# A change to a kernel

A Trainium2 kernel in raw Bass. Each change is traced through the code before it is run; then its result is given, and at the end why.

## The inputs

From the reference program:

~~~python
D_MODEL = 1024
BATCH = 1
SEQ = 256
DEPTH = 2
GRID_W = 64
CTX_LEN = 256
D_MIX = D_MODEL
HEAD_DIM = 64
CONV_CH = D_MIX // 4
CONV_K = 3
ATT_HEADS = D_MIX // 2 // HEAD_DIM
ATT_KV_HEADS = 2
ATT_GROUP = ATT_HEADS // ATT_KV_HEADS
WINDOW = 128
BLOCK = 128
GLA_HEADS = D_MIX // 4 // HEAD_DIM
GLA_DK = HEAD_DIM
GLA_DV = HEAD_DIM
GLA_RANK = 16
GLA_NORMALIZER = 16.0
GLA_CHUNK = 32
D_FF = ((8 * D_MODEL + 3 * 256 - 1) // (3 * 256)) * 256
N_MOD = 6
ROPE_BASE = 10000.0
EPS = 1e-6
COL_SIZES = (CONV_CH, CONV_CH, CONV_CH,
             ATT_HEADS * HEAD_DIM, ATT_KV_HEADS * HEAD_DIM, ATT_KV_HEADS * HEAD_DIM,
             GLA_HEADS * GLA_DK, GLA_HEADS * GLA_DK, GLA_HEADS * GLA_DV, GLA_HEADS * GLA_DV,
             2 * GLA_RANK)
N_IN = sum(COL_SIZES)
COL_SPLITS = tuple(int(v) for v in np.cumsum(COL_SIZES)[:-1])
N_MEM = 256
MLSTM_HEADS = 4
MLSTM_HEAD_DIM = D_MODEL // 16
MLSTM_WIDTH = MLSTM_HEADS * MLSTM_HEAD_DIM
MLSTM_CHUNK = 64
MLSTM_CONV = 4
def setup_inputs(seed=0):
    out = dict(first_inputs(seed))
    for name, value in second_inputs(seed + 1).items():
        if name != "x":
            out[name + "_2"] = value
    return out
def setup_inputs(seed=0):
    import zlib
    import numpy as np
    out = dict(_drawn_inputs(seed))
    spreads = {}
    factors = {'attn_sink': 3.886,
     'gla_norm_g': 3.989,
     'mlstm_b_i_2': 51.435,
     'conf_ln_b_2': 3.094,
     'norm_xattn_w_2': 3.54,
     'norm_final_w_2': 8.481,
     'mlstm_norm_w_2': 3.621}
    for name, (base, spread) in spreads.items():
        noise = np.random.default_rng([zlib.crc32(name.encode()), seed]).standard_normal(out[name].shape)
        drawn = base * np.exp(spread * noise) if base else spread * noise
        out[name] = __import__('jax').numpy.asarray(drawn.astype(out[name].dtype))
    for name, factor in factors.items():
        out[name] = (out[name] * factor).astype(out[name].dtype)
    return out
~~~

## The kernel

This version passes the check below. Parts that the changes do not touch are left out, as marked.

~~~python
from contextlib import ExitStack
import numpy as np
import concourse.bass as bass
from concourse import mybir
F32 = mybir.dt.float32
F32R = mybir.dt.float32r
U8 = mybir.dt.uint8
ALU = mybir.AluOpType
ACT = mybir.ActivationFunctionType
AX = mybir.AxisListType
P = 128
D = 1024
KT = D // P
T = 256
# ... lines 15 to 24 left out
AHEAD = 2
FFN_PIECES = FT + 2 * FT // 4
MOD_PIECES = 6 * D // 256
EARLY = 8
# ... lines 29 to 34 left out
    for layer in range(DEPTH):
# ... lines 36 to 38 left out
    for layer in range(DEPTH):
# ... lines 40 to 49 left out
for _name, _w in (("mean", P), ("pair", 2), ("ident", P), ("head_mean", P), ("tri", P), ("tri_r", P), ("ones", P),
# ... lines 51 to 55 left out
WINDOWS = (MOD_PIECES, 2 * MOD_PIECES - EARLY - MOD_PIECES)
# ... lines 57 to 60 left out
def stream_kinds():
    return (["mod"] * EARLY + ["split"] * FIRST_SPLITS[0] + ["mod"] * WINDOWS[0]
# ... lines 63 to 68 left out
def build(nc, A, y_out):
    with ExitStack() as ctx:
# ... lines 71 to 79 left out
        hT = sb("hT", [P, KT, 2 * T])
        h_lo = sb("h_lo", [P, KT, 2 * T], F32R, over="hT")
# ... lines 82 to 103 left out
        bank = [psum[:, i, :] for i in range(8)]
        Zt = Z[:, :].rearrange("p (f n) -> p f n", n=2 * T)
        hflat = hT[:, :, :].rearrange("p a b -> p (a b)")
        mixflat = mixT[:, :, :].rearrange("p a b -> p (a b)")
        def const(name, lo=0, hi=None):
            a, b = CONST[name]
            return cst[:, a + lo:(b if hi is None else a + hi)]
        def v(name, layer=0, lo=0, hi=None):
# ... lines 112 to 114 left out
        def sem(name):
            if name not in sems:
                sems[name] = ctx.enter_context(nc.semaphore(name))
            return sems[name]
        def await_next(e, name, n=1):
            k = seen[e.engine, name] = seen.get((e.engine, name), 0) + n
            e.wait_ge(sem(name), k)
        def base(e, name):
            return seen.get((e.engine, name), 0)
        def advance(e, name, n):
            seen[e.engine, name] = base(e, name) + n
# ... lines 126 to 150 left out
        def split_ahead(e, who, more=1, it=0, upto=None):
            wanted[who] = wanted.get(who, AHEAD) + more
            end = wanted[who] if upto is None else min(wanted[who], upto)
            for s in range(splits.get(who, 0), end):
                n = split_place(s)
                raw, hi, lo = ring[:, n % SLOTS, :], ring_hi[:, s % SPLITS, :], ring_lo[:, n % SLOTS, :]
                if who == "act":
                    e.wait_ge(sem(f"piece_in_{n % SLOTS}"), 16 * (n // SLOTS + 1) + it * (16 * LOOP // SLOTS))
                    if s >= SPLITS:
                        e.wait_ge(sem("piece_used"), split_place(s - SPLITS) + 1 + it * LOOP)
                    e.activation(hi, raw, ACT.Copy).then_inc(sem("piece_rounded"), 1)
                else:
                    e.wait_ge(sem("piece_rounded"), s + 1 + it * LOOP)
                    e.tensor_tensor(lo, raw, hi.bitcast(F32), ALU.subtract).then_inc(sem("piece_split"), 1)
            splits[who] = end
        def mm(pe, *args, last_of=None, **kw):
            ins = pe.matmul(*args, **kw)
            if last_of:
                ins.then_inc(sem(last_of), 1)
            elif stream["release"]:
                ins.then_inc(sem("piece_used"), 1)
                stream["release"] = False
            return ins
# ... lines 174 to 177 left out
        def pe_products(pe, groups, ready, who=None, late=None, at=range(4), inside=lambda k: None, before=lambda g: None):
# ... lines 179 to 181 left out
            def term(g, k):
# ... lines 183 to 185 left out
                for i, (w, a) in enumerate(((hi, 0), (hi, 1), (lo, 0))):
                    last = k == len(terms) - 1 and i == 2
                    mm(pe, bank[at[g % 4]][:, 0:n], stationary(w, a), moving(w, a), start=k == 0 and i == 0, stop=last,
                       last_of=f"product_in_{whose(g, who)}" if last else None)
                if k == len(terms) - 1 and (g + 1 == len(groups) or groups[g + 1][4] == "new"):
                    stream["release"] = True
            for g, group in enumerate(groups):
# ... lines 193 to 201 left out
                for k in range(len(group[0])):
                    if g == front - 1:
                        inside(k)
                        await_next(pe, ready)
                        for first in range(g):
                            term(first, k)
# ... lines 208 to 212 left out
        def take_products(e, me, groups, who=None, between=lambda g: None, upto=None, at=range(4)):
            for g, (_, rows_, n, evs, held) in enumerate(groups):
                if held == "new":
                    split_ahead(e, me, upto=upto)
                if whose(g, who) != me:
                    advance(e, f"product_out_{whose(g, who)}", 1)
# ... lines 219 to 238 left out
                        e.wait_ge(sem("product_out_act"), count)
# ... lines 240 to 257 left out
            return res
        def token_major(outs, first=0, lo=0, n=256, held="new"):
            res = []
            for i, out in enumerate(outs):
                t0 = (first + i) * P
                wide = 256 if lo == 0 else n
                terms = [((lambda _, p, k=k, t0=t0: h(p, k, t0, t0 + P)),
                          (lambda w, _, k=k: w[:, k * 256 + lo:k * 256 + lo + wide])) for k in range(KT)]
# ... lines 266 to 275 stand in the diff
                if k == tiles[0]:
                    await_next(pe, "squares_summed")
                else:
                    pe.wait_ge(sem("squared"), sq + k + 1)
                mm(pe, bank[b][:, n0:n1], const("mean"), hT[:, k, n0:n1], start=k == tiles[0], stop=k == tiles[-1],
                   last_of=last_of if k == tiles[-1] else None)
            advance(pe, "squared", KT)
        def act_square(act, k, n0, n1, gains=None):
            ins = act.activation(hT[:, k, n0:n1], xT[:, k, n0:n1], ACT.Square)
            if gains:
                ins = act.activation(hT[:, k, T:2 * T], xT[:, k, n0:n1], ACT.Square, scale=gains(k))
            ins.then_inc(sem("squared"), 1)
        def act_squares(act, n0, n1):
            for k in range(KT):
                act_square(act, k, n0, n1)
        def dve_sum_squares(dve, k, n0, n1, last):
            dve.wait_ge(sem("squared"), base(dve, "squared") + k + 1)
            ins = dve.tensor_tensor(hT[:, k, n0:n1], hT[:, k - 1, n0:n1], hT[:, k, n0:n1], ALU.add)
            if last:
                ins.then_inc(sem("squares_summed"), 1)
            else:
                link(dve, ins)
# ... lines 298 to 305 left out
        def dve_sum_residual(n):
            def step(dve, g):
                for k in {3: (1,), 5: (2, 3), 6: (4, 5)}.get(g, ()):
                    dve_sum_squares(dve, k, 0, n, k == 5)
                if g == KT - 1:
                    advance(dve, "squared", KT)
            return step
        def act_rms(act, b, n0, n1):
            await_next(act, "mean_square")
            rs = mixT[:, 0, n0:n1]
            link(act, act.activation(rs, bank[b][:, n0:n1], ACT.Ln, bias=EPS))
            act.activation(rs, rs, ACT.Exp, scale=-0.5).then_inc(sem("inverse_rms"), 1)
        def act_apply_tile(act, segments, k):
            await_next(act, "normed")
            for a, b, gain, shift, rs in segments:
                hi, z = a_hi[:, k, a:b], hT[:, k, a:b]
# ... lines 322 to 326 left out
        def dve_norm_tile(dve, segments, k):
            for a, b, gain, shift, rs in segments:
                ins = dve.scalar_tensor_tensor(hT[:, k, a:b], xT[:, k, a:b], gain(k), rs, ALU.mult, ALU.mult)
            ins.then_inc(sem("normed"), 1)
        def dve_rest_tile(dve, segments, k, ready):
            await_next(dve, "h_rounded")
            for a, b, gain, shift, rs in segments:
                hi, lo, z = a_hi[:, k, a:b].bitcast(F32), h_lo[:, k, a:b], hT[:, k, a:b]
                if shift is None:
                    ins = dve.tensor_tensor(lo, z, hi, ALU.subtract)
                else:
                    ins = dve.scalar_tensor_tensor(lo, z, shift(k), hi, ALU.add, ALU.subtract)
            ins.then_inc(sem(ready), 1)
# ... lines 340 to 350 stand in the diff
                if first <= g < first + KT:
                    act_apply_tile(act, [segment], g - first)
            return step
        def dve_later_half(dve, segment, first):
            def step(g):
                if first <= g < first + KT:
                    dve_norm_tile(dve, [segment], g - first)
                if first < g <= first + KT:
                    dve_rest_tile(dve, [segment], g - first - 1, "late_split")
            return step
        rs_last = hT[:, 0, T:2 * T]
        def pe_last_norm(pe, pre):
            for k in range(KT):
                if k % 2 == 0:
                    pe.wait_ge(sem("last_squared"), 4 * (pre == "o") + k // 2 + 1)
                mm(pe, bank[2][:, 0:T], const("mean"), hT[:, k, 0:T], start=k == 0, stop=k == KT - 1,
                   last_of="last_mean" if k == KT - 1 else None)
        def act_last_norm(act, pre):
            act.preload_act_table_set("natural_log")
            for b in range(4):
                act.wait_ge(sem(pre + "_x_added"), N_EXP * 4 + b + 1)
                act.activation(hT[:, 2 * b:2 * b + 2, 0:T], xT[:, 2 * b:2 * b + 2, 0:T], ACT.Square)\
# ... lines 373 to 376 left out
        def dve_last_norm(dve, pre):
            dve.wait_ge(sem("last_root"), 1 + (pre == "o"))
            for k in range(KT):
                ins = dve.scalar_tensor_tensor(hT[:, k, 0:T], xT[:, k, 0:T], v("final2", 0, k, k + 1), rs_last,
# ... lines 381 to 399 left out
        def pe_ffn(pe, run, off=0, ready="h_split", between=lambda f: None):
            def up(w, f, half, k):
                for i, (wp, ap) in enumerate(THREE):
                    last = k == KT - 1 and i == 2
                    mm(pe, ups(run)[2 * (f % 2) + half][:, 0:T], w[wp][:, k * 256 + half * P:k * 256 + (half + 1) * P],
                       h(ap, k, off, off + T), start=k == 0 and i == 0, stop=last,
                       last_of="up" if last and half else None)
# ... lines 407 to 421 left out
            for q in range(2 * FT):
# ... lines 423 to 427 left out
                for d in range(4):
                    for i, (wp, ap) in enumerate(THREE):
                        last = f == FT - 1 and i == 2
                        mm(pe, downs(run, half)[d][:, 0:T], w[wp][:, (q % 4) * 512 + d * P:(q % 4) * 512 + (d + 1) * P],
                           hid(f, ap), start=f == 0 and i == 0, stop=last, last_of="down" if last else None)
                if q % 4 == 3:
                    stream["release"] = True
        def act_ffn(act, run, off, gains=None, between=lambda f: None):
            act.preload_act_table_set("silu_and_others")
            for f in range(FT + 1):
                if f < FT:
                    split_ahead(act, "act")
# ... lines 440 to 449 left out
            for j in range(FT // 2):
                split_ahead(act, "act")
# ... lines 452 to 456 left out
        def dve_ffn(dve, run, off, gains, upto=4, n1=None, between=lambda f: None):
            n1 = off + T if n1 is None else n1
            for f in range(FT + 1):
                if f < FT:
                    split_ahead(dve, "dve")
# ... lines 462 to 469 left out
            for j in range(FT // 2):
                split_ahead(dve, "dve")
                if j == FT // 4 + 1:
                    for k in range(1, 4):
                        dve_sum_squares(dve, k, off, n1, k + 1 == upto)
# ... lines 475 to 481 left out
            for k in range(4, upto):
                dve_sum_squares(dve, k, off, n1, k + 1 == upto)
            advance(dve, "squared", KT)
        BUF, TURN, MIX = 3, 2, 3
        def s_buf(pair, i, e):
            b = 2 * (i % BUF) + e
            return hflat[:, b * 514:(b + 1) * 514] if pair["sinks"] else hT[:, b, 0:T]
# ... lines 489 to 495 left out
        def pe_attention(pe, pairs, between=lambda i: None):
# ... lines 497 to 499 left out
            for i in range(n + MIX):
                if i < n:
# ... lines 502 to 506 left out
                    for j in range(len(p["scores"][0])):
                        for e in range(2):
                            l, r, m = p["scores"][e][j]
                            last = j == len(p["scores"][0]) - 1
                            mm(pe, bank[(6 if p["apart"] else 0) + e][:, 0:m], l, r, start=j == 0, stop=last,
                               last_of=("decays_in" if p["apart"] else "scores") if last else None)
                    if i >= 1 and p["apart"]:
                        pe.wait_ge(sem("scores_read"), s_rd + 2 * i)
                    for e in range(2 if p["apart"] else 0):
                        l, r = p["apart"][e]
                        mm(pe, bank[e][:, 0:p["nk"]], l, r, start=True, stop=True, last_of="scores")
                if 0 <= i - TURN < n:
# ... lines 519 to 521 left out
                    for e in range(2):
                        pe.wait_ge(sem("probs"), p_rdy + 2 * j + e + 1)
                        for b in range(p["nk"] // P):
                            ins = pe.transpose(bank[2 + e][:, b * P:(b + 1) * P],
                                               s_buf(p, j, e)[:, b * P:(b + 1) * P], const("ident"))
                        ins.then_inc(sem("turned"), 1)
                if i >= MIX:
# ... lines 529 to 536 left out
                    for b, e in turns:
                        rows_, at = p["place"][e]
                        mm(pe, bank[4 + j % 2][rows_, at], p["v"][e][b], pt_buf(p, j, e)[:, b * P:(b + 1) * P],
                           start=b == 0, stop=b == nb - 1, last_of="mixed" if (b, e) == turns[-1] else None)
                between(i)
            advance(pe, "scores_read", 2 * n)
            advance(pe, "probs", 2 * n)
            advance(pe, "probs_turned", 2 * n)
            advance(pe, "heads_out", n)
            advance(pe, "neg_max", n)
        def act_attention(act, pairs, between=lambda i: None):
# ... lines 548 to 580 left out
            advance(act, "neg_max", n)
            advance(act, "turned", 2 * n)
            advance(act, "mixed", n)
            if pairs[0]["sinks"]:
                advance(act, "sink_put", 2 * n)
        def dve_attention(dve, pairs, between=lambda i: None):
# ... lines 587 to 629 left out
            advance(dve, "scores", 2 * n)
            advance(dve, "exps", 2 * n)
            advance(dve, "turned", 2 * n)
        def pool_sinks(pool, pairs, after):
# ... lines 634 to 642 left out
            advance(pool, "turned", 2 * len(pairs))
# ... lines 644 to 673 left out
        def pe_mod_piece(pe, m):
# ... lines 675 to 677 left out
            for k in range(KT):
                q = slice(k % 4 * 32, k % 4 * 32 + 32)
                mm(pe, bank[6 + m % 2][q, 0:256], c_mat[:, k, :], w[:, k * 256:(k + 1) * 256], start=k < 4, stop=k >= 4,
                   last_of="mod_sums" if k == KT - 1 else None)
            stream["release"] = True
        rows_m = mixflat[:, 3072:4096].rearrange("p (m n) -> p m n", m=4)
        def mod_row(m):
            for ms in (range(EARLY), *IN_HEADS):
# ... lines 686 to 688 left out
        def act_mod_rows(act, m):
            act.wait_ge(sem("mod_sums"), m + 1)
            act.activation(mod_row(m), bank[6 + m % 2][:, 0:256], ACT.Copy).then_inc(sem("mod_rows"), 1)
        def pe_mod_columns(pe, ms):
            pe.wait_ge(sem("mod_rows"), ms.stop)
            for m in ms:
                for j in range(2):
                    mm(pe, bank[7][:, 256 + 4 * m + 2 * j:258 + 4 * m + 2 * j], mod_row(m)[:, j * P:(j + 1) * P],
                       const("pair"), start=True, stop=True, last_of="mod_columns" if m == ms.stop - 1 and j == 1 else None)
        def dve_mod_take(dve, first, n):
            layer, p = divmod(first, MOD_PIECES)
            link(dve, dve.tensor_tensor(modT[:, layer, 2 * p:2 * (p + n), :],
                                        bank[7][:, 256 + 4 * first:256 + 4 * (first + n)].rearrange("p (j s) -> p j s", s=2),
# ... lines 702 to 711 left out
        IN_HEADS = (range(EARLY, EARLY + 12), range(MOD_PIECES + EARLY, MOD_PIECES + EARLY + 4))
        IN_LEVELS = (range(IN_HEADS[0].stop, MOD_PIECES + EARLY), range(IN_HEADS[1].stop, 2 * MOD_PIECES))
        def pe_first(pe):
# ... lines 715 to 720 left out
            for m in range(4, EARLY):
                pe_mod_piece(pe, m)
            pe_mod_columns(pe, range(EARLY))
        def act_first(act):
            act.wait_ge(sem("c_in"), 16)
            act.wait_ge(sem("c_cleared"), 1)
            act.activation(c_mat[:, :, 0:2], c_in[:, :].rearrange("p (k s) -> p k s", s=2), ACT.Silu)\
               .then_inc(sem("c_ready"), 1)
            act_mod_rows(act, 0)
# ... lines 730 to 744 stand in the diff
                if i < n:
                    pe_mod_piece(pe, IN_HEADS[layer][i])
            return step
        def act_mod_heads(act, layer):
            def step(i):
                if 0 < i <= len(IN_HEADS[layer]):
                    act_mod_rows(act, IN_HEADS[layer][i - 1])
# ... lines 752 to 754 left out
        def b1_segment(layer, which, s):
            return (s * T, (s + 1) * T, (lambda k: a1[:, layer, which, k, s:s + 1]),
                    (lambda k: modT[:, layer, 24 * which + k, s:s + 1]), mixT[:, 0, s * T:(s + 1) * T])
# ... lines 758 to 760 left out
        def pe_in_steps(pe, layer):
            def step(g):
                if g == GATES_IN:
                    pe_gla_gates(pe, layer)
                if g == TURNS:
                    pe.wait_ge(sem("neg_abs"), 2 * layer + 2)
                    for j in range(5):
                        mm(pe, bank[4 + j // 2][:, j % 2 * T:(j % 2 + 1) * T], const("rot"), Zt[:, 6 + j, 0:T],
                           start=True, stop=True, last_of="rotated")
                    for t in range(4):
                        ins = pe.transpose(bank[7][:, t * P:(t + 1) * P], Zt[:, 18, t * P:(t + 1) * P], const("ident"))
# ... lines 772 to 793 left out
                    dve.wait_ge(sem("product_out_act"), in_outs[layer] + 3)
# ... lines 795 to 802 left out
        def dve_rope(dve):
            await_next(dve, "rotated", 5)
            for j in range(5):
                z, t = Zt[:, 6 + j, 0:T], TURNED[:, j, :]
                dve.tensor_tensor(t, bank[4 + j // 2][:, j % 2 * T:(j % 2 + 1) * T], const("sin"), ALU.mult)\
                   .then_inc(sem("rotated_read"), 1)
                link(dve, dve.tensor_tensor(z, z, const("cos"), ALU.mult))
# ... lines 810 to 823 left out
        def b1_pairs(layer):
            pairs = []
            for s in range(2 if layer == 0 else 1):
                for t in range(4):
                    for q in range(TT):
# ... lines 829 to 831 left out
                        if s == 0:
                            mask = const("masks", 0, 512) if q == 1 else const("masks", 384, 896)
                        else:
                            mask = const("masks", 128, 384)
# ... lines 836 to 857 left out
        def pe_gla_gates(pe, layer):
            for t in range(4):
                for d in range(2):
                    ps = bank[4 + 2 * d + t // 2][:, (t % 2) * 256:(t % 2 + 1) * 256]
                    at = slice(32 * d, 32 * d + 17)
                    mm(pe, ps, lr_ones[at, t * P:(t + 1) * P], gate_w[at, layer, :], start=True, stop=True,
                       last_of="gates" if t % 2 else None)
        def pe_gla_decays(pe):
            for half in range(2):
                await_next(pe, "log_gates")
                for d in range(2):
                    for c in range(2):
                        for t in (2 * half, 2 * half + 1):
                            mm(pe, bank[4 + 2 * d + c][:, t * P:(t + 1) * P],
                               gG[:, t, d * 256 + c * P:d * 256 + (c + 1) * P],
                               const("tri" if d == 0 else "tri_r"), start=True, stop=True,
                               last_of="decays" if t == 3 else None)
# ... lines 875 to 910 left out
        def pe_gla_levels(pe, layer):
            tiles = range(4 if layer == 0 else 2)
            rd = base(pe, "gram_read")
            for t in tiles:
                if t == 3:
                    pe.wait_ge(sem("gram_read"), rd + 1)
                for h in range(4):
                    r = slice((h % 2) * HD, (h % 2 + 1) * HD)
                    mm(pe, gram(t, h), GK[r, h // 2, t * P:(t + 1) * P],
                       GQ[r, h // 2, t * P:(t + 1) * P], start=True, stop=True,
                       last_of="grams" if h == 3 else None)
            nt = len(tiles)
            pe_mod_columns(pe, IN_HEADS[layer])
            for l in range(LEVELS):
                await_next(pe, "level")
                for t in tiles:
# ... lines 927 to 930 left out
                    for h in range(4):
                        r = slice((h % 2) * HD, (h % 2 + 1) * HD)
                        at = slice(t * P, (t + 1) * P)
                        mm(pe, gram(t, h), keys_at[r, h // 2, at], queries_at[r, h // 2, at], start=True, stop=True,
                           last_of="grams" if h == 3 else None)
# ... lines 936 to 939 left out
            advance(pe, "gram_read", nt * (1 + LEVELS))
            pe.wait_ge(sem("gram_read"), base(pe, "gram_read"))
        HEAD_COLUMNS = (2, 2 + len(IN_LEVELS[0]) // 2 + 1)
        def act_gla_levels(act, layer):
            n = 2 * T if layer == 0 else T
            for l in range(LEVELS):
# ... lines 946 to 949 left out
                for m in in_level(layer, l - 1) if l else ():
                    act_mod_rows(act, m)
# ... lines 952 to 966 left out
        def dve_gla_levels(dve, layer):
# ... lines 968 to 990 left out
            for t in range(nt):
                dve.wait_ge(sem("grams"), gr + t + 1)
                eye = const("ident").unsqueeze(1).to_broadcast([P, 2, P])
# ... lines 994 to 1012 left out
            advance(dve, "grams", nt * (1 + LEVELS))
            advance(dve, "gram_read", nt * (1 + LEVELS))
# ... lines 1015 to 1018 left out
            first, end = batch(layer)
            await_next(dve, "mod_columns", len(IN_LEVELS[layer]) // 2 + 1)
            if layer == 0:
                dve_mod_take(dve, first, MOD_PIECES - first)
                first = MOD_PIECES
            dve_mod_take(dve, first, end - first)
# ... lines 1025 to 1028 left out
        def pe_gla_out(pe, layer):
            outs = (0, 1, 2, 3) if layer == 0 else (0, 1)
            def turn(b):
                await_next(pe, "keys_decayed")
                for j in (2 * b, 2 * b + 1):
                    d, t = STEPS[j]
                    for c in range(2):
                        ins = pe.transpose(kv(j)[:, c * P:(c + 1) * P], gK[:, d, c, KEY_TILES[d].index(t), :],
                                           const("ident"))
                ins.then_inc(sem("keys_turned"), 1)
            def within(ts):
                for t in ts:
                    for h in range(4):
                        mm(pe, gO[(h % 2) * HD:(h % 2 + 1) * HD, h // 2, t, :],
                           tok[:, t * 384 + P + h * HD:t * 384 + P + (h + 1) * HD], gA[:, t, h, :],
                           start=t % 2 == 0 and h < 2, stop=False, skip_group_check=True)
            def step(b):
                await_next(pe, "keys_copied")
                for j in (2 * b, 2 * b + 1):
                    t = STEPS[j][1]
                    for c in range(2):
                        mm(pe, kv(j)[:, c * P:(c + 1) * P], gKt[:, j, c * P:(c + 1) * P],
                           tok[:, t * 384 + P + c * P:t * 384 + P + (c + 1) * P], start=True, stop=True,
                           last_of="state_step" if j % 2 and c == 1 else None)
# ... lines 1053 to 1061 left out
            first = base(pe, "state_first")
            own = base(pe, "state")
            uses = [(i, d) for i in range(3) for d in range(2) if ORDER[d][i + 1] in outs]
            for i, d in uses:
                t = ORDER[d][i + 1]
                if i == 0:
                    pe.wait_ge(sem("state_first"), first + d + 1)
# ... lines 1069 to 1112 left out
        def pe_head_means(pe, layer):
            n = 2 * T if layer == 0 else T
            for c in range(2):
                await_next(pe, "gla_squared")
                mm(pe, bank[5 + c][:, 0:n], const("head_mean"), gSq[:, c, 0:n], start=True, stop=True,
                   last_of="gla_mean_square")
# ... lines 1119 to 1201 left out
        def pe_mixer(pe, layer):
            def step(g):
                if g == CONV:
                    w = whole_slot(pe)
                    pe.wait_ge(sem("shifted"), 256 * (layer + 1))
                    for c in range(2):
                        for m in range(8):
                            for q in range(4):
                                at = ((c * 4 + q) * 8 + m) * 32
                                mm(pe, bank[5][32 * q:32 * q + 32, c * T:(c + 1) * T], w[:, at:at + 32],
                                   CPS[:, c, q, 4 * m:4 * m + T], start=m == 0, stop=m == 7,
                                   last_of="conv_sums" if m == 7 and q == 3 else None)
# ... lines 1214 to 1219 left out
                if g == MEANS:
                    await_next(pe, "conv_out", 2)
                    for c in range(2):
                        mm(pe, bank[6][:, 0:T], const("mean"), z2(6 + c), start=c == 0, stop=c == 1,
                           last_of="ln_mean" if c == 1 else None)
                if g == VARS:
                    for c in range(2):
                        await_next(pe, "ln_squared")
                        mm(pe, bank[7][:, 0:T], const("mean"), z2(8 + c), start=c == 0, stop=c == 1,
                           last_of="ln_var" if c == 1 else None)
# ... lines 1230 to 1276 left out
                    dve.wait_ge(sem("product_out_act"), act_outs[layer] + 3 + c)
# ... lines 1278 to 1286 left out
                    dve.wait_ge(sem("product_out_act"), act_outs[layer] + 8)
# ... lines 1288 to 1484 left out
        def pe_router(pe):
            for t in range(2):
                for k in range(KT):
                    out = bank[4 + 2 * t + k // 4][:, (k % 4) * P:(k % 4 + 1) * P]
                    for part in range(2):
                        mm(pe, out, h(part, k, t * P, (t + 1) * P).bitcast(F32), const("ident"), start=part == 0,
                           stop=part == 1, last_of="h_turned" if part == 1 and k % 4 == 3 else None)
            await_next(pe, "choices")
            mm(pe, bank[0][:, 0:N_EXP], const("tri"), RK[:, 0, :], start=True, stop=True)
            for b, last in ((1, "tri"), (2, "ones")):
                mm(pe, bank[b][:, 0:N_EXP], const("ones"), RK[:, 0, :], start=True, stop=False)
                mm(pe, bank[b][:, 0:N_EXP], const(last), RK[:, 1, :], start=False, stop=True,
                   last_of="choice_counts" if b == 2 else None)
            phase_end(pe)
        PAIRS = FT // 2
        def pe_scatter(pe, pre, s, i, blocks):
            pe.wait_ge(sem(pre + "_y_copied"), s * 2 + 2)
            for b in blocks:
                if b >= 2:
                    pe.wait_ge(sem(pre + "_x_added"), s * 4 + b - 1)
                for c in range(2):
                    d = 2 * b + c
                    mm(pe, bank[6 + b % 2][:, c * T:(c + 1) * T], y_e[:, d * P:(d + 1) * P], place_w[1 - i],
                       start=True, stop=True, last_of=pre + "_scattered" if c == 1 else None)
# ... lines 1509 to 1514 left out
        def pe_gather(pe, pre, r, pair):
            pe.wait_ge(sem(pre + "_selected"), r + 1)
            for k in range(KT if pair else 0):
                for t in range(2):
                    mm(pe, g_sums[k // 4][:, k % 4 * T:(k % 4 + 1) * T], g_tok[t][:, k * P:(k + 1) * P],
                       select[:, t, :, :].rearrange("p u n -> p (u n)"), start=t == 0, stop=False)
                for t in range(2):
                    mm(pe, g_sums[k // 4][:, k % 4 * T:(k % 4 + 1) * T], g_tok[2 + t][:, k * P:(k + 1) * P],
                       select[:, t, :, :].rearrange("p u n -> p (u n)"), start=False, stop=t == 1,
                       last_of=pre + "_gathered" if k % 4 == 3 and t == 1 else None)
            for t in range(2):
                ins = pe.transpose(bank[3][:, t * P:(t + 1) * P], select_w[:, t, :], const("ident"))
# ... lines 1527 to 1535 left out
        def dve_select(dve, pre, following, pair):
            for t in range(2):
                pos = POS[:, t, following[0]]
                ins = dve.tensor_scalar(select_w[:, t, :], const("iota"), pos, GT[:, t, following[0]],
                                        ALU.is_equal, ALU.mult)
                for u in range(2 if pair else 0):
                    ins = dve.tensor_scalar(select[:, t, u, :], const("iota"), POS[:, t, following[u]], None,
# ... lines 1543 to 1550 left out
        def pe_expert(pe, pre, r, i, it, pair):
            def turn(j):
# ... lines 1553 to 1557 left out
                for c in range(2):
                    ins = pe.transpose(bank[2 + j % 2][:, c * P:(c + 1) * P], hid_tok[j % 2][:, c * P:(c + 1) * P],
                                       const("ident"))
                ins.then_inc(sem(pre + "_turned"), 1)
            pe.wait_ge(sem(pre + "_slots_split"), pair * 2 + 2)
            for j in range(PAIRS):
                if j >= 2:
                    pe.wait_ge(sem(pre + "_full"), r * PAIRS + j - 1)
                for k in range(KT):
                    if k % 4 == 0:
                        w = piece_slot(pe, it=it)
                    for m, (wp, ap) in enumerate(THREE):
                        last = k == KT - 1 and m == 2
                        mm(pe, bank[j % 2], g_part[ap][:, (2 * k + i) * P:(2 * k + i + 1) * P],
                           w[wp][:, k % 4 * 512:(k % 4 + 1) * 512], start=k == 0 and m == 0, stop=last,
                           last_of=pre + "_up" if last else None)
# ... lines 1574 to 1579 left out
            for q in range(2 * FT):
# ... lines 1581 to 1587 left out
                for m, (wp, ap) in enumerate(THREE):
                    last = f == FT - 1 and m == 2
                    mm(pe, bank[4 + half], hid_e(f, ap), w[wp][:, (q % 4) * 512:(q % 4 + 1) * 512],
                       start=f == 0 and m == 0, stop=last, last_of=pre + "_down" if last else None)
# ... lines 1592 to 1598 left out
        def act_expert(act, pre, r, i, it, pair):
            for j in range(PAIRS + 1):
                if j < PAIRS:
                    split_ahead(act, "act", 2, it=it)
# ... lines 1603 to 1608 left out
                else:
                    split_ahead(act, "act", it=it)
# ... lines 1611 to 1615 left out
            for j in range(PAIRS):
                if j:
                    split_ahead(act, "act", it=it)
# ... lines 1619 to 1624 left out
        def dve_expert(dve, pre, r, i, it, pair, following):
            for j in range(PAIRS + 1):
                if j < PAIRS:
                    split_ahead(dve, "dve", 2, it=it)
# ... lines 1629 to 1635 left out
                else:
                    split_ahead(dve, "dve", it=it)
# ... lines 1638 to 1644 left out
            for j in range(PAIRS):
                if j:
                    split_ahead(dve, "dve", it=it)
# ... lines 1648 to 1651 left out
        def pe_experts(pe, pre, first):
            n0, s0 = stream["n"], stream["s"]
            pe_gather(pe, pre, 0, True)
            release_now(pe)
            if first:
                with pe.Fori(0, N_EXP // 2, 1) as e:
                    for i in range(2):
                        pe_expert(pe, pre, e * 2 + i, i, e + first, e)
# ... lines 1660 to 1665 left out
            stream["n"], stream["s"] = n0, s0
        def act_experts(act, pre, first):
            n0, w0 = splits["act"], wanted["act"]
# ... lines 1669 to 1671 left out
            if first:
                with act.Fori(0, N_EXP // 2, 1) as e:
                    for i in range(2):
                        act_expert(act, pre, e * 2 + i, i, e + first, e)
# ... lines 1676 to 1678 left out
            splits["act"], wanted["act"] = n0, w0
        def dve_experts(dve, pre, first):
            n0, w0 = splits["dve"], wanted["dve"]
            dve_select(dve, pre, (slice(0, 1), slice(1, 2)), True)
            dve_gather(dve, pre, 0)
            if first:
                with dve.Fori(0, N_EXP // 2, 1) as e:
                    for i in range(2):
                        dve_expert(dve, pre, e * 2 + i, i, e + first, e,
# ... lines 1688 to 1692 left out
            splits["dve"], wanted["dve"] = n0, w0
# ... lines 1694 to 1719 left out
        def pe_mem_mean(pe, f):
            if f == MEM_ROOT - 1:
                pe.wait_ge(sem("mem_summed"), 1)
                mm(pe, bank[4][:, 0:T], const("mean"), hT[:, KT - 1, T:2 * T], start=True, stop=True, last_of="mem_mean")
        def act_mem_root(act, f):
            if f == MEM_SQUARES:
                act.wait_ge(sem("mem_in"), 16)
            if MEM_SQUARES <= f < MEM_SQUARES + KT:
                k = f - MEM_SQUARES
                act.activation(hT[:, k, T:2 * T], xT[:, k, T:2 * T], ACT.Square).then_inc(sem("mem_squared"), 1)
# ... lines 1730 to 1734 left out
        def dve_mem_norm(dve, f):
# ... lines 1736 to 1738 left out
            if 0 < k < KT:
                ins = dve.tensor_tensor(hT[:, k, T:2 * T], hT[:, k - 1, T:2 * T], hT[:, k, T:2 * T], ALU.add)
# ... lines 1741 to 1765 left out
        def _(sp):
# ... lines 1767 to 1770 left out
                sp.dma_start(ring[:, s, :], src).then_inc(sem(f"piece_in_{s}"), 16)
            for n in range(2 * SLOTS):
                if n == 2:
                    sp.dma_start(xT[:, :, 0:T], A["xT"]).then_inc(sem("x_in"), 16)
                    sp.dma_start(xT[:, :, T:2 * T], A["ctxT"]).then_inc(sem("x_in"), 16)
                if n == 4:
                    sp.dma_start(vec[:, :], A["vectors"]).then_inc(sem("vectors_in"), 16)
# ... lines 1778 to 1784 stand in the diff
            rounds = n_pieces // SLOTS
            with sp.Fori(2, rounds, 1) as r:
                for s in range(SLOTS):
                    sp.wait_ge(sem("piece_used"), (r - 1) * SLOTS + s + 1)
                    load(r * SLOTS + s, s)
            for s in range(n_pieces % SLOTS):
                sp.wait_ge(sem("piece_used"), (rounds - 1) * SLOTS + s + 1)
                load(rounds * SLOTS + s, s)
# ... lines 1793 to 1801 left out
            for half in range(2):
                sp.wait_ge(sem("y_ready"), half + 1)
                tiles = slice(4 * half, 4 * half + 4)
                sp.dma_start(y_out[:, tiles, :], hT[:, tiles, 0:T]).then_inc(sem("y_stored"), 16)
# ... lines 1806 to 1854 left out
                    phase_end(pe)
                    with pe.If(pe.value_load(overflow[0:1, 0:1], min_val=0, max_val=1) > 0):
                        pe_experts(pe, "o", N_EXP // 2)
                        pe_last_norm(pe, "o")
                    pe.nop()
        @block.scalar
        def _(act):
            for layer in range(DEPTH):
# ... lines 1863 to 1872 stand in the diff
                steps = act_in_steps(act, layer)
                take_products(act, "act", b1_groups(layer), B1_WHO, lambda g: (later(g), steps(g)), FIRST_SPLITS[layer])
                phase_end(act)
                act_attention(act, b1_pairs(layer), act_mod_heads(act, layer))
                phase_end(act)
                act_gla_levels(act, layer)
                act_gla_out(act, layer)
                act_gla_norm(act, layer)
# ... lines 1881 to 1883 left out
                act_rms(act, 5, 0, n)
                act_apply(act, [b1_segment(layer, 1, 0)])
                if layer == 0:
                    act_ffn(act, 0, 0, between=act_later_half(act, b1_segment(0, 1, 1), 3))
# ... lines 1888 to 1890 left out
            for layer in range(DEPTH):
# ... lines 1892 to 1894 left out
                else:
                    act_rms(act, 4, 0, T)
# ... lines 1897 to 1905 left out
                act_rms(act, 4, 0, T)
# ... lines 1907 to 1914 left out
                act_rms(act, 4, 0, T)
# ... lines 1916 to 1926 left out
                        act_experts(act, "o", N_EXP // 2)
                        act_last_norm(act, "o")
                    act.nop()
        @block.vector
        def _(dve):
            for layer in range(DEPTH):
                n = 2 * T if layer == 0 else T
                if layer == 0:
# ... lines 1935 to 1941 stand in the diff
                    dve.wait_ge(sem("rest_in"), 48)
                    link(dve, dve.tensor_copy(lvl_mask[:, :, :].rearrange("p l n -> p (l n)"), Z[:, 0:LEVELS * P]))
                dve.memset(lr_ones, 1.0).then_inc(sem("masks_taken"), 1)
                later = dve_later_half(dve, b1_segment(1, 0, 1), 0) if layer else lambda g: None
                steps = dve_in_steps(dve, layer)
                take_products(dve, "dve", b1_groups(layer), B1_WHO, lambda g: (later(g), steps(g)), FIRST_SPLITS[layer])
                phase_end(dve)
                dve_attention(dve, b1_pairs(layer))
# ... lines 1950 to 1957 left out
                dve_apply(dve, [b1_segment(layer, 1, 0)])
                if layer == 0:
                    dve_ffn(dve, 0, 0, lambda q: gate_gain(0, 1)(q, 0), KT,
                            between=dve_later_half(dve, b1_segment(0, 1, 1), 3))
                    dve_ffn(dve, 1, T, lambda q: gate_gain(0, 1)(q, 1))
                else:
                    dve_ffn(dve, 2, 0, lambda q: gate_gain(1, 1)(q, 0), n1=2 * T, between=lambda f: dve_mem_norm(dve, f))
            for layer in range(DEPTH):
                if layer == 0:
                    dve_two_norms(dve)
                    await_next(dve, "inverse_rms")
                    dve_apply(dve, [two_segment])
                    dve_first_normed(dve)
                else:
                    await_next(dve, "inverse_rms")
                    dve_apply(dve, [b2_segment("norm_mix", 1)])
# ... lines 1974 to 1981 left out
                dve_apply(dve, [b2_segment("norm_x", layer)])
# ... lines 1983 to 1990 left out
                dve_apply(dve, [b2_segment("norm_ffn", layer)])
# ... lines 1992 to 2019 left out
def constants():
# ... lines 2021 to 2023 left out
    c["mean"] = np.full((P, P), 1.0 / D)
# ... lines 2025 to 2039 left out
    after = np.where(r[None, :] >= r[:, None], 0.0, NEG)
# ... lines 2041 to 2081 left out
def kernel(**inputs):
# ... lines 2083 to 2088 left out
    for l in range(DEPTH):
# ... lines 2090 to 2095 left out
        if l == 0:
            pieces += [mods[0:EARLY], by_columns(w), mods[EARLY:EARLY + MOD_PIECES], by_columns(out)]
        else:
            pieces += [by_columns(w), mods[EARLY + MOD_PIECES:], by_columns(out)]
# ... lines 2100 to 2114 left out
    pieces.append(pieces[-2 * N_EXP][0:AHEAD])
# ... lines 2116 to 2159 left out
~~~

## The check

Each version is built for the chip and then run in the instruction-level simulator with its race detector on. The run must end, and the outputs must be finite and agree with the reference within bounds. A version can fail by a data race, a semaphore race, a deadlock, NaN or inf, wrong values, a read of memory that it has not written, or a refusal by the build. The simulator fills memory that was never written with NaN and refuses most reads of bytes that still belong to an earlier tile.

## Change 1, to the kernel above

~~~diff
--- before.py
+++ after.py
@@ -266,10 +266,9 @@
                 res.append((terms, P, wide, copy(out, n), held if i == 0 else "same"))
             return res
         def pe_norm(pe, n0, n1):
-            for k in range(KT):
-                await_next(pe, "squared")
-                mm(pe, bank[0][:, n0:n1], const("mean"), hT[:, k, n0:n1], start=k == 0, stop=k == KT - 1,
-                   last_of="mean_square" if k == KT - 1 else None)
+            await_next(pe, "squares_summed")
+            mm(pe, bank[0][:, n0:n1], const("mean"), hT[:, KT - 1, n0:n1], start=True, stop=True, last_of="mean_square")
+            advance(pe, "squared", KT)
         def pe_mean(pe, b, tiles, n0, n1, last_of="mean_square"):
             sq = base(pe, "squared")
             for k in tiles:
@@ -340,11 +339,13 @@
         def act_apply(act, segments):
             for k in range(KT):
                 act_apply_tile(act, segments, k)
-        def dve_apply(dve, segments):
+        def dve_apply(dve, segments, first=lambda: None):
             for k in range(KT):
                 dve_norm_tile(dve, segments, k)
                 if k:
                     dve_rest_tile(dve, segments, k - 1, "h_split")
+                else:
+                    first()
             dve_rest_tile(dve, segments, KT - 1, "h_split")
         def act_later_half(act, segment, first):
             def step(g):
@@ -730,15 +731,22 @@
             act_mod_rows(act, 1)
             act.wait_ge(sem("x_in"), 32)
             act_squares(act, 0, 2 * T)
-            for m in range(2, EARLY):
+            for m in range(2, 4):
                 act_mod_rows(act, m)
+            act_rms(act, 0, 0, 2 * T)
+            for m in range(4, EARLY):
+                act_mod_rows(act, m)
+            split_ahead(act, "act", 0)
         def dve_first(dve):
             dve.memset(c_mat[:, :, :], 0.0).then_inc(sem("c_cleared"), 1)
+            dve.wait_ge(sem("x_in"), 32)
+            for k in range(1, KT):
+                dve_sum_squares(dve, k, 0, 2 * T, k == KT - 1)
+            advance(dve, "squared", KT)
+            split_ahead(dve, "dve", -1)
             dve.wait_ge(sem("vectors_in"), 16)
             await_next(dve, "mod_columns")
             dve_mod_take(dve, 0, EARLY)
-            dve.wait_ge(sem("x_in"), 32)
-            advance(dve, "squared", KT)
         def pe_mod_heads(pe, layer):
             n = len(IN_HEADS[layer])
             def step(i):
@@ -1778,7 +1786,7 @@
                 if n >= SLOTS:
                     sp.wait_ge(sem("piece_used"), n - SLOTS + 1)
                 load(n, n % SLOTS)
-                if n == EARLY:
+                if n == EARLY + AHEAD:
                     sp.dma_start(cst[:, N_FIRST:N_CONST], A["constants"][:, N_FIRST:N_CONST]).then_inc(sem("rest_in"), 16)
                     sp.dma_start(Z[:, 0:LEVELS * P], A["level_masks"]).then_inc(sem("rest_in"), 16)
                     sp.dma_start(gate_w[:, :, :], A["gate_w"]).then_inc(sem("rest_in"), 16)
@@ -1863,10 +1871,10 @@
                 n = 2 * T if layer == 0 else T
                 if layer == 0:
                     act_first(act)
-                act_rms(act, 0, 0, 2 * T)
-                if layer == 0:
                     act_apply(act, [b1_segment(0, 0, 0), b1_segment(0, 0, 1)])
+                    act.wait_ge(sem("masks_taken"), 1)
                 else:
+                    act_rms(act, 0, 0, 2 * T)
                     act_apply(act, [b1_segment(1, 0, 0)])
                 in_outs[layer] = base(act, "product_in_act")
                 later = act_later_half(act, b1_segment(1, 0, 1), 0) if layer else lambda g: None
@@ -1935,7 +1943,7 @@
                     dve_first(dve)
                 await_next(dve, "inverse_rms")
                 if layer == 0:
-                    dve_apply(dve, [b1_segment(0, 0, 0), b1_segment(0, 0, 1)])
+                    dve_apply(dve, [b1_segment(0, 0, 0), b1_segment(0, 0, 1)], lambda: split_ahead(dve, "dve", 1))
                 else:
                     dve_apply(dve, [b1_segment(1, 0, 0)])
                 if layer == 0:
~~~

### Trace

**Step 1, the hunks.**
- `pe_norm`: eight matmuls on `hT[:, k]` become one on `hT[:, KT-1]` into `bank[0]`. It waits on `squares_summed`, and `squared` advances by 8.
- `dve_apply`: a `first` callback runs after norm tile 0.
- `act_first`: rows 2 and 3, then `act_rms` (bank 0, `mixT[:, 0, 0:512]`), rows 4 to 7, then `split_ahead(act, "act", 0)`.
- `dve_first`: the `x_in` wait moves up, seven square sums are added, and `split_ahead(dve, "dve", -1)` comes before the modulation take.
- SP: the `rest_in` loads move from n = 8 to n = 10.
- ACT block: layer 0 loses its outer `act_rms` and gains a wait `masks_taken >= 1`. Layer 1 keeps its `act_rms`.
- DVE block: `split_ahead(dve, "dve", 1)` is passed as the callback.

**Step 2, the square sums.** `act_square` increments `squared` once per tile, after writing `hT[:, k, 0:512]`. On DVE the base is 0. Trip k=1 waits for 2 and forms tile1 = tile0 + tile1. Trip k=4 waits for 5, and k=7 waits for 8. Does a same-engine read of the previous sum go stale? The Trainium skill's VectorE page says the DRAIN does not protect such a read. Trips 1 to 6 go through `link(dve, ins)`, the kernel's chaining helper, whose body is left out, and trip 7 increments `squares_summed`. The sum reaching PE is x0²+...+x7². The `mean` matrix holds 1/D, so one matmul gives the same mean as eight accumulated ones. The output is 512 fp32, one bank, and `start=True, stop=True` opens and closes the group.

**Step 3, counters.** `squares_summed` gains one DVE increment and one PE `await_next`, so later waits shift by one on both sides. PE formerly made eight `await_next` calls on `squared` and now advances by 8. DVE still advances by 8 once, after its sums. The sums use base 0, which is correct at that place. `mean_square` and `inverse_rms` each keep one increment and one wait in layer 0's first norm.

**Step 4, can PE, ACT and DVE block each other?** ACT does rows 0 and 1, the squares, rows 2 and 3, then waits for `mean_square`. PE's printed tail is `for m in range(4, EARLY)` and then `pe_mod_columns`. The lines before it, and the call of `pe_norm`, are left out. If the mean is issued between pieces 3 and 4, where the loop is split, PE needs only the squares and sums, and these need no later PE work. ACT then goes on to rows 4 to 7. A call after `pe_mod_columns` would stop ACT, because the columns wait for `mod_rows` 8. The printed lines do not show the place; the loop's split at 4 matches ACT's new split at 4.

**Step 5, does the early root overwrite live rows?** `act_rms` writes `mixflat[:, 0:512]`. `rows_m` begins at 3072, so it is clear, but the address of the early rows is in left-out lines. With the mean before piece 4, the old ACT could already write the root after row 7 while PE was reading the columns. An overlap would therefore have been exposed before too. The move creates no demonstrated new overlap.

**Step 6, split counts.** For DVE, `wanted` starts at AHEAD=2: with -1 it becomes 1, so s=0 is split. With +1 in the callback it becomes 2, so s=1 is split. `take_products` then makes it 3 and goes on with s=2. ACT starts at 2 with +0 and rounds s=0 and 1, then also reaches 3. DVE waits for `piece_rounded` 1 and 2, and both come before `act_apply`. There is thus no cycle through the wait for `normed`.

**Step 7, the data of those splits.** The first two split pieces follow the eight mod pieces, at n=8 and 9. ACT waits on the matching `piece_in` before its copy. DVE waits for the rounded copy before it writes `ring_lo` in the same slot index, so the raw read is finished. SP loads 8 and 9 need `piece_used` 9-SLOTS and 10-SLOTS, all from mod pieces PE can finish without a split. `mod_columns` does not wait for DVE's split either, so the DVE split before its `mod_columns` wait closes.

**Step 8, is n = 10 ever reached?** The loop is `range(2 * SLOTS)`, and the value of SLOTS is left out. D_FF is 2816, FT is 22 and FFN_PIECES is 22+11=33, so one pair of experts consumes 66 pieces. Static slots in `Fori` need SLOTS to divide the trip's pieces. The old condition n=8 needed SLOTS of at least 5. The divisors of 66 that qualify start at 6, so the loop has at least 12 trips. With six slots, load 10 needs `piece_used` 5, which PE fires at piece 5. The three `rest_in` DMAs are issued, and the DVE wait for 48 ends.

**Step 9, Z and the masks.** DVE's splits used to come after the masks copy, so no product could be complete before it. Now both first pieces are split earlier, and PE may finish group 0 while `Z[:, 0:LEVELS*P]` still holds masks. ACT's drain into Z would race. `act.wait_ge(sem("masks_taken"), 1)` stands before `take_products`, and the increment on the `lr_ones` memset follows the linked copy. DVE's own drains follow that copy in its program. There is no cycle: DVE reaches the increment after its rest tiles, which need only `h_rounded` from the already issued `act_apply`.

**Step 10, reuse of `hT` and bank 0.** DVE normalises after `inverse_rms`, which follows PE's read of `hT[:, 7]` and ACT's read of bank 0. The first product into bank 0 waits for `h_split`, later still. The modulation take still precedes the norm, so a1 and the shifts are ready. ACT writes `a_hi` only after `normed`, hence after the column matmuls.

**Step 11, operands.** The added DVE ops are fp32 SBUF adds and subtracts of full partitions. The matmul is SBUF into one PSUM bank. Both forms occur elsewhere in the code.

**Step 12, weighing.** No fault follows from the printed lines. The riskiest new access is ACT's drain into Z while the masks are there, closed by the added `masks_taken` wait. The remaining doubt is the unseen place of `pe_norm` and the early rows' address. The forecast is a pass.

Verdict before the run: it passes the check (chance of passing: 84 in 100).

### Result

The version passed the check.

## Why change 1 passed

A near version failed with a data race:

~~~text
RaceCondition: Single-core race (core 0)
WRITE(Z_55) without proper synchronization with prior op READ(Z_55) which is DVE instruction #45, but this WRITE is only synchronized with DVE instructions through #44.
Prior Instruction I-24000 : DVE TensorCopy wait:S[rest_in]>=48 out=[dt.uint8@lvl_mask_63_set:[[896, 128], [1, 896]]] in=[dt.float32@Z_55_set:[[11264, 128], [1, 896]]]  update:S[own_DVE]++1
Current Instruction I-19297 : ACT Activation wait:S[product_in_act]>=1 out=[dt.float32@Z_55_set:[[11264, 128], [1, 512]]] in=[dt.float32@psum_set:[[4096, 128], [1, 512]], 0, 1, 0] func=ActivationFunctionType.Copy  update:S[product_out_act]++1
~~~

From that version to this one:

~~~diff
--- before.py
+++ after.py
@@ -1873,4 +1873,5 @@
                     act_first(act)
                     act_apply(act, [b1_segment(0, 0, 0), b1_segment(0, 0, 1)])
+                    act.wait_ge(sem("masks_taken"), 1)
                 else:
                     act_rms(act, 0, 0, 2 * T)
~~~

The place that could most easily break is `Z`. It holds the level masks until DVE's `tensor_copy` into `lvl_mask`, and ACT drains its first product into it.

Before the change, the first `split_ahead` of DVE in the printed code came in layer 0's `take_products`, after that copy. A product needs `piece_split`, so `product_in_act` implied that the copy was done. Now `split_ahead(dve, "dve", -1)` and the callback `split_ahead(dve, "dve", 1)` split two pieces ahead of the copy. The `h_split` increments also precede it. PE can finish a first product while DVE still reads `Z`.

The added `act.wait_ge(sem("masks_taken"), 1)` restores the order. Its increment is on the `lr_ones` memset, after the `link`ed copy.

The near version lacks only that line. Its message names the pair: DVE TensorCopy reading `Z_55` columns 0 to 895, and ACT Activation waiting `product_in_act>=1` and writing columns 0 to 511. ACT was ordered only through DVE #44, while the copy is #45.

The rule comes from the message and the code: a semaphore orders only what precedes its increment. The shortened mean is kept right by the chained sums, seven on DVE, ending in `squares_summed`.

On a chip. No chip run of this version is shown, and a pass in the simulator leaves that open.

The trace in hindsight. The forecast was right. Step 9 decided it: it found that the early splits remove the old order between the masks copy and ACT's drain into `Z`, and named the wait that replaces it. The near version's message confirms that reading.



Step 4 guessed where `pe_norm` is called, step 5 left the address of the early rows open, and step 8 inferred SLOTS from 66 pieces per pair, a guess about LOOP. The pass settles for the simulator that the run ends and that no race on those rows was found. It does not show the value of SLOTS or the place of the call.

To carry over. When preparation such as a piece split is moved ahead of a copy that frees a buffer, check whether its semaphore was what ordered another engine's write to that buffer, and find the wait that now does so.
